# A change to a kernel

A Trainium2 kernel in raw Bass. Each change is traced through the code before it is run; then its result is given, and at the end why.

## The inputs

From the reference program:

~~~python
D_MODEL = 1024
BATCH = 1
SEQ = 512
DEPTH = 1
CHUNK = 64
EPS = 1e-6
ADA_PARTS = 6
M_HEADS = 4
M_HEAD_DIM = 256
M_WIDTH = M_HEADS * M_HEAD_DIM
CONV_WIDTH = 4
F_BIAS_LO = 3.0
F_BIAS_HI = 6.0
D_HEADS = 4
D_QK_DIM = 128
D_V_DIM = 2 * D_QK_DIM
D_QK_WIDTH = D_HEADS * 2 * D_QK_DIM
D_V_WIDTH = D_HEADS * D_V_DIM
Q_BLOCK = 128
IN_WIDTH = 2 * M_WIDTH + M_WIDTH + M_WIDTH + 2 * M_HEADS + 2 * D_QK_WIDTH + D_V_WIDTH + 2 * D_MODEL
P_HEADS = 8
N_KEYS = 128
N_EXPERTS = N_KEYS * N_KEYS
P_TOPK = 16
P_QUERY_DIM = 256
P_HALF = P_QUERY_DIM // 2
P_TOKEN_BLOCK = 128
kernel_name = "hybrid_mlstm_diffattn_peer_block"
_drawn_inputs = setup_inputs
def setup_inputs(seed: int = 0) -> dict:
    key = jax.random.key(seed)
    ks = jax.random.split(key, 26)
    f32 = jnp.float32
    def nrm(k, shape, scale):
        return jax.random.normal(k, shape, f32) * scale
    def gain(k, width):
        return 1.0 + nrm(k, (DEPTH, width), 0.05)
    f_bias = jnp.linspace(F_BIAS_LO, F_BIAS_HI, M_HEADS, dtype=f32)
    b_if = jnp.concatenate([nrm(ks[9], (DEPTH, M_HEADS), 0.1),
                            f_bias + nrm(ks[10], (DEPTH, M_HEADS), 0.1)], axis=-1)
    return {
        "x": nrm(ks[0], (BATCH, SEQ, D_MODEL), 1.0),
        "c": nrm(ks[1], (BATCH, D_MODEL), 1.0),
        "w_ada": nrm(ks[2], (DEPTH, D_MODEL, ADA_PARTS * D_MODEL), 0.5 * D_MODEL ** -0.5),
        "b_ada": nrm(ks[3], (DEPTH, ADA_PARTS * D_MODEL), 0.01),
        "g_pre_mix": gain(ks[4], D_MODEL),
        "g_post_mix": gain(ks[5], D_MODEL),
        "g_pre_ffn": gain(ks[6], D_MODEL),
        "g_post_ffn": gain(ks[7], D_MODEL),
        "w_in": nrm(ks[8], (DEPTH, D_MODEL, IN_WIDTH), D_MODEL ** -0.5),
        "b_if": b_if,
        "conv_w": nrm(ks[11], (DEPTH, CONV_WIDTH, 2 * M_WIDTH), CONV_WIDTH ** -0.5),
        "conv_b": nrm(ks[12], (DEPTH, 2 * M_WIDTH), 0.01),
        "m_head_gain": gain(ks[13], M_WIDTH),
        "lam_q1": nrm(ks[14], (DEPTH, D_QK_DIM), 0.1),
        "lam_k1": nrm(ks[15], (DEPTH, D_QK_DIM), 0.1),
        "lam_q2": nrm(ks[16], (DEPTH, D_QK_DIM), 0.1),
        "lam_k2": nrm(ks[17], (DEPTH, D_QK_DIM), 0.1),
        "d_head_gain": gain(ks[18], D_V_WIDTH),
        "w_br_m": nrm(ks[19], (DEPTH, M_WIDTH, D_MODEL), M_WIDTH ** -0.5),
        "w_br_d": nrm(ks[20], (DEPTH, D_V_WIDTH, D_MODEL), D_V_WIDTH ** -0.5),
        "w_out": nrm(ks[21], (DEPTH, D_MODEL, D_MODEL), D_MODEL ** -0.5),
        "w_query": nrm(ks[22], (DEPTH, D_MODEL, P_HEADS * P_QUERY_DIM), D_MODEL ** -0.5),
        "sub_keys": nrm(ks[23], (DEPTH, P_HEADS, 2, N_KEYS, P_HALF), P_HALF ** -0.5),
        "expert_u": nrm(ks[24], (DEPTH, N_EXPERTS, D_MODEL), D_MODEL ** -0.5),
        "expert_v": nrm(ks[25], (DEPTH, N_EXPERTS, D_MODEL), (P_HEADS * P_TOPK) ** -0.5),
    }
def setup_inputs(seed=0):
    import zlib
    import numpy as np
    out = dict(_drawn_inputs(seed))
    spreads = {}
    factors = {'g_post_ffn': 4.135, 'conv_b': 7.845}
    for name, (base, spread) in spreads.items():
        noise = np.random.default_rng([zlib.crc32(name.encode()), seed]).standard_normal(out[name].shape)
        drawn = base * np.exp(spread * noise) if base else spread * noise
        out[name] = jnp.asarray(drawn.astype(out[name].dtype))
    for name, factor in factors.items():
        out[name] = (out[name] * factor).astype(out[name].dtype)
    return out
~~~

## The kernel

This version passes the check below. Parts that the changes do not touch are left out, as marked.

~~~python
import math
from contextlib import ExitStack
import numpy as np
import concourse.bass as bass
# ... lines 5 to 10 stand in the diff
AX_X = mybir.AxisListType.X
P = 128
D = 1024
T = 512
KD = D // P
NT = T // P
EPS = 1e-6
HEADS = 4
DH = 256
DQK = 128
CHUNK = 64
CONV = 4
PH = 8
NK = 128
TOPK = 16
HALVES = 2
GC = 256
LAM_INIT = 0.8 - 0.6 * math.exp(-0.3 * 0)
NEG = -3.0e38
C_QK, C_MV, C_MO, C_IF = 0, 2 * D, 3 * D, 4 * D
C_DQ = C_IF + 2 * HEADS
C_DV, C_GM, C_GD = C_DQ + 2 * D, C_DQ + 3 * D, C_DQ + 4 * D
R_BADA, R_GPREMIX, R_GPOSTMIX, R_GPREFFN, R_GPOSTFFN, R_CONVB, R_C, NROWS_A = 0, 48, 56, 64, 72, 80, 96, 104
R_CONVW, R_MGAIN, R_DGAIN, NROWS_B = 0, 64, 72, 80
def wait(eng, sem, value):
    if isinstance(value, int) and value <= 0:
        return
    eng.wait_ge(sem, value)
def pairs(eng, count, peel, peel_last=False):
    first, end = int(peel), count - int(peel_last)
    if peel:
        yield 0
    if end == first + 1:
# ... lines 44 to 47 left out
    if peel_last and count > first:
        yield count - 1
# ... lines 50 to 52 left out
class Alloc:
# ... lines 54 to 61 left out
    def sb(self, name, shape, dt=F32):
        return self.stack.enter_context(self.nc.sbuf_tensor(f"{self.tag}_{name}", shape, dt))
    def ps(self, name, shape, dt=F32):
        return self.stack.enter_context(self.nc.psum_tensor(f"{self.tag}_{name}", shape, dt))
# ... lines 66 to 89 left out
def head_block(nc, con, slots, A, x_src, hi, lo):
    pairs_of, by_pe = [(p, KD // 2 + p) for p in range(KD // 2)], (0, 1, 2, 3)
    order = [g for pair in pairs_of for g in pair]
    with Alloc(nc, "head") as al:
# ... lines 94 to 100 left out
        row = [al.sb(f"row{i}", [1, GC]) for i in range(2)]
# ... lines 102 to 110 left out
        rows_in, rows_b_in, consts, cols_ready, silu_ready = map(
# ... lines 112 to 116 left out
        acc_step, summed_up, ada_done, scale_done, lam_in, lam_prod, lam_sum, lam_exp, lam_done = map(
            al.sem, ("acc_step", "summed_up", "ada_done", "scale_done", "lam_in", "lam_prod", "lam_sum", "lam_exp",
                     "lam_done"))
        summed, meaned, powed, normed, turned, modded, hi_done, lo_done, row_done, row_kept = map(
# ... lines 121 to 126 left out
        def _(sp):
# ... lines 128 to 148 left out
            for half, sems in enumerate(([landed[g] for g in order[-2:]], late)):
                ks = slice(half * KD // 2, (half + 1) * KD // 2)
# ... lines 151 to 155 left out
        def _(pool):
# ... lines 157 to 160 left out
            pool.iota(con.iota[:], pattern=[[1, P]], base=0, channel_multiplier=0,
# ... lines 162 to 165 left out
            pool.affine_select(out=con.sel[:], in_=con.sel[:], compare_op=ALU.is_equal, fill=0.0, base=0,
# ... lines 167 to 170 left out
        def _(pe):
# ... lines 172 to 185 left out
            def turn_columns(g):
                if g in by_pe:
                    i = in_turn.index(g)
                    pe.wait_ge(row_kept, i + 1)
                    src, one, inner = row[i % 2], con.ones[0:1, 0:1], slice(0, 1)
                else:
                    i = vec.index(g)
                    pe.wait_ge(acc_step, KD * (i + 1))
                    src, one, inner = acc[i % 2], con.ones[:, 0:1], slice(0, P)
# ... lines 195 to 222 left out
        def _(act):
# ... lines 224 to 231 left out
            for p, pair in enumerate(pairs_of):
                for g in pair:
                    if g in by_pe:
# ... lines 235 to 237 left out
                        act.activation(row[n_pe % 2][:], ps_row[n_pe % 2][0:1, 0:GC], ACT.Copy).then_inc(row_kept, 1)
# ... lines 239 to 251 left out
        def _(dve):
# ... lines 253 to 260 left out
            def low(k):
                dve.wait_ge(modded, k + 1)
                dve.wait_ge(hi_done, k + 1)
                dve.tensor_tensor(lo[:, k], h[:, k % HBUF], as_f32(hi[:, k]), ALU.subtract).then_inc(lo_done, 1)
            i, turned_at = 0, []
            for p, pair in enumerate(pairs_of):
# ... lines 267 to 280 left out
                ks = slice(2 * p, 2 * p + 2)
# ... lines 282 to 296 left out
            dve.scalar_tensor_tensor(out=con.lam[:], in0=esum[:, 0:1], scalar=LAM_INIT, in1=esum[:, 1:2],
                                     op0=ALU.add, op1=ALU.subtract).then_inc(lam_done, 1)
# ... lines 299 to 311 left out
def project_block(nc, tag, slots, sections, make, ada=None, following=None, split_first=False):
    with Alloc(nc, tag) as al:
        raw, landed, base = slots.raw, slots.landed, 16 * slots.loads
        whi, wlo = slots.whi, slots.wlo
        before = 0 if split_first else 1
# ... lines 317 to 320 left out
        al.freed = freed
        empty_vector, empty_scalar = make(al)
        if ada:
# ... lines 324 to 327 left out
            ada_in, acc_step, summed_up, ada_done = map(al.sem, ("ada_in", "acc_step", "summed_up", "ada_done"))
# ... lines 329 to 334 left out
        parts = [slice(k, k + 2) for k in range(0, KD, 2)]
# ... lines 336 to 362 left out
        def _(pool):
            for kind, groups, load, operand, gb, ub, per in plan:
                for it in pairs(pool, groups // 2, gb == 0):
                    for s in range(2):
# ... lines 367 to 369 left out
                        pool.tensor_tensor(wlo[s][:], raw[s][:], as_f32(whi[s][:]), ALU.subtract).then_inc(w_lo, 1)
            if following:
                pool.wait_ge(w_hi, g0 + 1 - before)
                pool.tensor_tensor(wlo[0][:], raw[0][:], as_f32(whi[0][:]), ALU.subtract).then_inc(w_lo, 1)
        @block.tensor
        def _(pe):
            for kind, groups, load, operand, gb, ub, per in plan:
                for it in pairs(pe, groups // 2, gb == 0):
                    for s in range(2):
# ... lines 379 to 382 left out
                        for c in range(per):
# ... lines 384 to 386 left out
                            for k in range(KD):
# ... lines 388 to 392 left out
                                if kind != "N":
                                    cs = slice(c * P, (c + 1) * P)
# ... lines 395 to 397 left out
                                else:
                                    ts = slice(c * P, (c + 1) * P)
# ... lines 400 to 432 left out
        def _(dve):
            if split_first:
                dve.wait_ge(landed[0], base + 16)
            for n, part in enumerate(parts if split_first else ()):
# ... lines 437 to 439 left out
                dve.tensor_tensor(wlo[0][:, part], raw[0][:, part], as_f32(whi[0][:, part]),
                                  ALU.subtract).then_inc(lo_sem, 1)
# ... lines 442 to 461 left out
class Aside:
    GROUPS, UNITS = 4, 8
    def __init__(self, al, slots, load, hT, dst, bank):
# ... lines 465 to 468 left out
        self.hi_done, self.lo_done, self.unit_done, self.unit_kept = map(
# ... lines 470 to 475 left out
    def split_hi(self, act, g, part):
        ks = slice(part * KD // 2, (part + 1) * KD // 2)
# ... lines 478 to 481 left out
    def split_lo(self, dve, g, part):
        ks = slice(part * KD // 2, (part + 1) * KD // 2)
        dve.wait_ge(self.hi_done, 2 * (g - 1) + part + 1)
        dve.tensor_tensor(self.wlo[g % 2][:, ks], self.slots.raw[g % 2][:, ks], as_f32(self.whi[g % 2][:, ks]),
                          ALU.subtract).then_inc(self.lo_done, 1)
    def products(self, pe, u, quarter):
        g, s, cs = u // 2, u // 2 % 2, slice(u % 2 * P, (u % 2 + 1) * P)
# ... lines 489 to 545 left out
def mlstm_block(nc, con, slots, load, hT, sg, following, qk, v, out_gate, pre, y_hi, y_lo):
# ... lines 547 to 557 left out
    with Alloc(nc, "mlstm") as al:
# ... lines 559 to 575 left out
        (act_pre, dve_pre, ones_done, cols_t, col_done, floor_done, gb_done, ex_done, ee_done, mask_done, s_done,
         pt_done, pv_done, den_done, cell_done, ss_done, ms_done, pow_done, y_done, tr_done, tmp_done, hi_done,
         lo_done) = map(al.sem, (
# ... lines 579 to 685 left out
        def _(dve):
            dve.wait_ge(act_pre, 3)
            dve.scalar_tensor_tensor(out=lf, in0=gates[:, 1], scalar=0.0, in1=logf, op0=ALU.min,
                                     op1=ALU.subtract).then_inc(dve_pre, 1)
# ... lines 690 to 693 left out
            dve.tensor_tensor(a[:], gates[:, 0], fsum[:], ALU.subtract).then_inc(dve_pre, 1)
# ... lines 695 to 697 left out
            dve.scalar_tensor_tensor(out=nm[:], in0=fsum[:], scalar=-1.0, in1=g[:], op0=ALU.mult,
                                     op1=ALU.subtract).then_inc(dve_pre, 1)
# ... lines 700 to 704 left out
            def exponents(n):
# ... lines 706 to 709 left out
                dve.tensor_scalar(ex[n % 2][:, 0:w], gb[:, h, i * P:T], a_col[:, i, h:h + 1], 0.0, ALU.subtract,
# ... lines 711 to 736 left out
            for n in range(N + LATE):
# ... lines 738 to 758 left out
                for h in behind(n, LATE):
                    for c in range(2):
                        dve.wait_ge(hi_done, 2 * h + c + 1)
                        dve.tensor_tensor(y_lo[:, 2 * h + c], tmp[:, c], as_f32(y_hi[:, 2 * h + c]),
                                          ALU.subtract).then_inc(lo_done, 1)
                for h in behind(n, 0):
                    cells(h)
def gated_branch_block(nc, tag, slots, load, y, sg, merged, following, m_hl=None, ada=None):
    def make(al):
        prod = [al.sb(f"prod{i}", [P, T]) for i in range(2)]
        added, m_hi_done, m_lo_done, sig_done = map(al.sem, ("added", "m_hi_done", "m_lo_done", "sig_done"))
        def vector(dve, units_of, units):
            for sec, it, s, c, u, bank, freed in units_of:
# ... lines 772 to 776 left out
                else:
# ... lines 778 to 784 left out
                    dve.tensor_tensor(m_hl[1][:, ch], prod[c][:], as_f32(m_hl[0][:, ch]),
                                      ALU.subtract).then_inc(m_lo_done, 1)
# ... lines 787 to 812 left out
def attention_block(nc, con, slots, load, hT, sg, following, qk, v, y_hi, y_lo):
# ... lines 814 to 823 left out
    with Alloc(nc, "attn") as al:
# ... lines 825 to 835 left out
        (s_done, masked, max_done, nb_done, p_done, rs_done, w_done, p1_done, a_done, at_done, awt_done, o_done,
         ss_done, ms_done, pow_done, y_done, tr_done, hi_done, lo_done) = map(al.sem, (
# ... lines 838 to 923 left out
        def _(dve):
# ... lines 925 to 935 left out
            def weights(n):
# ... lines 937 to 945 left out
                dve.scalar_tensor_tensor(out=aw[:, 0:w], in0=p[n % 2][0][:, 0:w], scalar=rs[n % 2][:, 0:1],
                                         in1=p1w[:, 0:w], op0=ALU.mult, op1=ALU.subtract).then_inc(a_done, 1)
# ... lines 948 to 958 left out
            for n in range(N + 3):
# ... lines 960 to 969 left out
                for h, c in ended(n - 1):
                    dve.wait_ge(hi_done, 2 * h + c + 1)
                    gain = con.cols_b[:, R_DGAIN + 2 * h + c:R_DGAIN + 2 * h + c + 1]
                    dve.scalar_tensor_tensor(out=y_lo[:, 2 * h + c], in0=ps_y[:], scalar=gain,
                                             in1=as_f32(y_hi[:, 2 * h + c]), op0=ALU.mult,
                                             op1=ALU.subtract).then_inc(lo_done, 1)
# ... lines 976 to 989 left out
def middle_block(nc, con, x_src, y, x1, hi, lo):
    with Alloc(nc, "mid") as al:
# ... lines 992 to 1004 left out
        (diag_done, spread, row_done, ss_done, ms_done, pow_done, yg_done, sum_done, stored, normed, turned, modded,
         hi_done, even_lo, odd_lo) = map(al.sem, (
             "diag_done", "spread", "row_done", "ss_done", "ms_done", "pow_done", "yg_done", "sum_done", "stored",
# ... lines 1008 to 1018 left out
        def _(act):
# ... lines 1020 to 1022 left out
            def keep_row(row, k):
                act.wait_ge(spread, k + 1)
                act.activation(row[:, k % KD * P:(k % KD + 1) * P], ps[k % 2][:], ACT.Copy).then_inc(row_done, 1)
# ... lines 1026 to 1044 left out
        def _(pool):
# ... lines 1046 to 1048 left out
            for k in range(1, KD, 2):
                pool.wait_ge(hi_done, k + 1)
                pool.tensor_tensor(lo[:, k], h[:, k % HBUF], as_f32(hi[:, k]), ALU.subtract).then_inc(odd_lo, 1)
        @block.tensor
        def _(pe):
# ... lines 1054 to 1056 left out
            for k in range(2 * KD):
                pe.wait_ge(diag_done, k + 1)
                wait(pe, row_done, k - 1)
                pe.matmul(ps[k % 2][:], con.ones[:], diag[k % 2][:], start=True, stop=True).then_inc(spread, 1)
# ... lines 1061 to 1071 left out
        def _(dve):
            def diagonal(col, k):
                wait(dve, spread, k - 1)
# ... lines 1075 to 1098 left out
            for k in range(KD):
                dve.wait_ge(modded, k + 1)
                dve.tensor_copy(hi[:, k], h[:, k % HBUF]).then_inc(hi_done, 1)
                if k % 2 == 0:
                    dve.wait_ge(hi_done, k + 1)
                    dve.tensor_tensor(lo[:, k], h[:, k % HBUF], as_f32(hi[:, k]), ALU.subtract).then_inc(even_lo, 1)
class Consts:
    def __init__(self, al):
        self.ident, self.ones = al.sb("ident", [P, P]), al.sb("ones", [P, P])
        self.iota, self.pow_half = al.sb("iota", [P, P]), al.sb("pow_half", [P, 8])
# ... lines 1109 to 1117 left out
def mixer(nc, con, slots, A, hT, x1):
    x, w = A["x"].rearrange("b s d -> (b s) d"), A["w_in"][0]
    w_br_m, w_br_d = w_group(A["w_br_m"][0], 0), w_group(A["w_br_d"][0], 0)
    with Alloc(nc, "mix") as al:
        merged, sg = al.sb("merged", [P, KD, T]), al.sb("sg", [P, KD, T])
        with Alloc(nc, "pre") as ap:
            out_gate, pre = merged, ap.sb("pre", [P, HEADS, T])
            with Alloc(nc, "m_in") as ai:
                qk, v = ai.sb("qk", [P, 2 * KD, T]), ai.sb("v", [P, NT, HEADS, DH + 1])
# ... lines 1127 to 1133 left out
        with Alloc(nc, "d_in") as ai:
            qk, v = ai.sb("qk", [P, 2 * KD, T]), ai.sb("v", [P, NT, HEADS, DH + 1])
# ... lines 1136 to 1157 left out
U_RING, R_STEPS, G_STEPS, G_TOK = 4, 12, 16, 8
TD = T - P
ND = TD // P
SLOTS = PH * TOPK
ROWS = 4
NEXP = NK
class Routing:
    def __init__(self, ai, store):
        flat = store.rearrange("p a b -> p (a b)")
        self.taken = 0
        def part(shape, dt=F32):
            size = shape[0] * shape[1]
# ... lines 1170 to 1173 left out
            return ap.rearrange("p (a b) -> p a b", b=shape[1])
        self.top = [part([HC, TOPK]) for t in range(NT)]
        self.ix = [part([HC, TOPK], U32) for t in range(NT)]
        self.sc = [part([NT * HALVES, NK]) for i in range(2)]
        self.struck = part([NT * HALVES, NK])
        self.kept, self.found, self.searched = map(ai.sem, ("kept", "found", "searched"))
    def search(self, dve, h, piece):
        sc, struck, lo8, hi8 = self.sc[h % 2], self.struck, slice(0, 8), slice(8, 16)
# ... lines 1182 to 1210 left out
def query_block(nc, con, slots, ring, A, hT, qry, keys, rt, uhi, ulo, cut_hi, cut_lo):
    with Alloc(nc, "query") as al:
# ... lines 1213 to 1215 left out
        keys_t = al.sb("keys_t", [P, HC, NK])
        bank = [al.ps(f"bank{i}", [P, T]) for i in range(4)]
        ps = [al.ps(f"ps{i}", [P, 4, NK]) for i in range(4)]
        freed = [al.sem(f"freed{i}") for i in range(4)]
        keys_in, w_hi, w_lo, units, turned, keys_kept, scored = map(al.sem, (
# ... lines 1221 to 1224 left out
        def _(sp):
            for i in range(2):
                half = A["sub_keys"][0][i * PH // 2:(i + 1) * PH // 2]
                sp.dma_start(keys[i], half.rearrange("h c n d -> n (h c) d")).then_inc(keys_in, 16)
# ... lines 1229 to 1235 left out
        def _(pool):
            for g in range(1, PH):
                pool.wait_ge(w_hi, g)
                pool.tensor_tensor(wlo[g % 2][:], raw[g % 2][:], as_f32(whi[g % 2][:]), ALU.subtract).then_inc(w_lo, 1)
        @block.tensor
        def _(pe):
            def group(g):
# ... lines 1243 to 1245 left out
                for c in range(2):
                    b = (2 * g + c) % 4
                    wait(pe, freed[b], g // 2)
                    cs, i = slice(c * P, (c + 1) * P), 0
# ... lines 1250 to 1266 left out
            for q in range(4):
                for m in range(4):
                    mm = pe.transpose(ps[q][:, m, :], keys[q // 2][:, 4 * (q % 2) + m, :], con.ident[:])
# ... lines 1270 to 1277 left out
        def _(act):
# ... lines 1279 to 1284 left out
            for g in range(PH):
# ... lines 1286 to 1295 left out
                if g == PH - 2:
                    act.wait_ge(ring.u_in[0], 16)
                    act.activation(uhi[0][:], ring.tile[0].rearrange("p (k n) -> p k n", k=KD), ACT.Copy).then_inc(cut_hi, 1)
            keep_scores(PH - 1)
        @block.vector
        def _(dve):
# ... lines 1302 to 1308 left out
            dve.tensor_tensor(ulo[0][:], ring.tile[0].rearrange("p (k n) -> p k n", k=KD), as_f32(uhi[0][:]),
                              ALU.subtract).then_inc(cut_lo, 1)
class Gathered:
    def __init__(self, al):
# ... lines 1313 to 1317 left out
        self.idx_done, self.dot_done, self.raw_done, self.coef_done, self.acc_done = map(
# ... lines 1319 to 1343 left out
            dve.tensor_scalar(self.acc[:], v, self.coef[:, 0:1], None, ALU.mult).then_inc(self.acc_done, 1)
        else:
            dve.wait_ge(self.acc_done, r)
            dve.scalar_tensor_tensor(out=self.acc[:], in0=v, scalar=self.coef[:, r:r + 1], in1=self.acc[:],
                                     op0=ALU.mult, op1=ALU.add).then_inc(self.acc_done, 1)
PAIR_BLOCKS = (0, 0, 1, 16), (16, 1, 4, 8), (40, 4, 8, 4), (56, 8, 16, 1)
PAIRS = 64
N_SEARCH = LATE_HEADS * PIECES
N_ROUTE = N_SEARCH + NT * R_STEPS
N_MID, N_HOT = 4, TD // G_TOK
N_HOT0 = N_ROUTE + N_MID
N_TAIL = NEXP - N_HOT0 - N_HOT
LAST_FLUSH = [N_HOT0 + N_HOT + 4 * (i + 1) for i in range(4)]
def slots_of_steps():
    inside = [[] for n in range(NEXP)]
    r = 0
    for n in range(N_SEARCH + R_STEPS + 4, NEXP):
        if (n < N_ROUTE and n % 4 == 0) or N_ROUTE <= n < N_HOT0 or (N_HOT0 <= n < N_HOT0 + N_HOT and n % 2 == 0) or (n >= N_HOT0 + N_HOT and n % 4 != 3):
            inside[n].append(r)
            r += 1
    outside = [[] for n in range(NEXP)]
    left, over = SLOTS - r, NEXP - 8
    for n in range(over):
        if (n + 1) * left // over > n * left // over:
            outside[n].append(r)
            r += 1
    assert r == SLOTS
    return inside, outside
IN_AT, OUT_AT = slots_of_steps()
RING = U_RING
G_RUN = 4 * 8 * G_TOK
def experts_block(nc, con, ring, hot, hot_all, stage, early, got, rt, A, hT, acts, gmat, x1, dst, vhi, vlo, cut_hi, cut_lo):
    u = A["expert_u"]
    with Alloc(nc, "xin") as al:
        raw, landed = ring.tile, ring.u_in
        cut_of = [x.rearrange("p (k n) -> p k n", k=KD) for x in raw]
        uhi, ulo, act_t, slot, gsum, ginv = early
        spare, taken = stage[1][:].rearrange("p a b -> p (a b)"), [0]
        def part(shape, dt=F32):
            size = shape[0] * shape[1]
            ap = spare[:, taken[0]:taken[0] + size]
            taken[0] += size
            if dt != F32:
                ap = ap.bitcast(dt)
            return ap.rearrange("p (a b) -> p a b", b=shape[1])
        cand, cand2 = part([PH, PAIRS]), part([PH, PAIRS])
        pick = [part([SLOTS, TOPK]) for c in range(2)]
        ixf = [part([HC, TOPK]) for i in range(2)]
        best, bpos, eg, ge = part([PH, TOPK]), part([PH, TOPK], U32), part([PH, TOPK]), part([PH, TOPK])
        shifted = [part([PH, TOPK], U32) for i in range(3)]
# ... lines 1394 to 1400 stand in the diff
        kept, ranked, picked = [al.sem(f"kept{i}") for i in range(4)], al.sem("ranked"), al.sem("picked")
# ... lines 1402 to 1411 stand in the diff
        x = al.sb("x", [P, NT, D])
# ... lines 1413 to 1419 stand in the diff
        (vhi_done, vlo_done, wt_done, whi_done, wlo_done, used, x_in, ss_done, chain_done, pow_done, yg_done, dve_sum,
         pool_sum, stored, ss0_done, ms0_done, pow0_done, y0_done, sum0_done) = map(al.sem, (
             "vhi_done", "vlo_done", "wt_done", "whi_done", "wlo_done", "used", "x_in", "ss_done", "chain_done",
             "pow_done", "yg_done", "dve_sum", "pool_sum", "stored", "ss0_done", "ms0_done", "pow0_done", "y0_done",
             "sum0_done"))
        END = NEXP - 7
        block = al.block()
        assert N_TAIL > 0 and N_TAIL % 4 == 0
        STAGES, RANKS = 10, 9
        @block.sync
        def _(sp):
            def every(n):
                if n >= 4:
                    sp.wait_ge(lo_done, n - 3)
                    sp.dma_start(raw[n % U_RING], u[n * P:(n + 1) * P, :]).then_inc(landed[n % U_RING], 16)
                    sp.wait_ge(gelu_done, n - 3)
                    sp.dma_start(acts[(n - 4) * P:(n - 3) * P, :], act_t[n % 4][:]).then_inc(kept[n % 4], 16)
            def gates(gi, q):
                if q >= 12:
                    flush(gi, 0, q - 12)
                if 4 <= q < 8 and gi > 0:
                    flush(gi - 1, 1, q - 4)
            def flush(gi, h, piece):
                rows, some = slice(piece * NK // 4, (piece + 1) * NK // 4), slice(piece * NK // 16, (piece + 1) * NK // 16)
                sp.wait_ge(staged, 2 * (G_STEPS * gi + 8 * h + 8))
                sp.dma_start(gmat[some, 2 * gi + h].rearrange("g j x -> j g x"),
                             stage[h][:, rows, :].rearrange("p (g i) t -> p g (i t)", i=4)).then_inc(flushed[h], 16)
            for n in range(NEXP):
                every(n)
                if N_HOT0 <= n < N_HOT0 + N_HOT:
                    gates((n - N_HOT0) // G_STEPS, (n - N_HOT0) % G_STEPS)
                elif n in LAST_FLUSH:
                    flush(N_HOT // G_STEPS - 1, 1, LAST_FLUSH.index(n))
            sp.wait_ge(g_done, 2 * N_HOT)
            for h in range(2):
                sp.wait_ge(flushed[h], 64 * (N_HOT // G_STEPS))
            sp.dma_start(g4[0], gmat[0].rearrange("b j x -> j b x")).then_inc(g_in[0], 16)
            for n in range(NEXP, NEXP + 4):
                m, rows = n - NEXP, slice((n - NEXP) * P, (n - NEXP + 1) * P)
# ... lines 1459 to 1463 left out
                sp.dma_start(acts[(n - 4) * P:(n - 3) * P, :], act_t[n % 4][:]).then_inc(kept[n % 4], 16)
            for i in range(4):
                sp.wait_ge(kept[i], 16 * NEXP // 4)
            sp.dma_start(g4[1], gmat[1].rearrange("b j x -> j b x")).then_inc(g_in[1], 16)
            for n in range(RING, NEXP):
                s, rows = n % RING, slice(n * P, (n + 1) * P)
# ... lines 1470 to 1473 left out
                if s == RING - 1 and n + 1 < NEXP:
                    k = (n + 1) // RING
                    sp.dma_start(g4[k % 2], gmat[k].rearrange("b j x -> j b x")).then_inc(g_in[k % 2], 16)
                if n == NEXP // 2:
                    for t in range(NT):
                        sp.dma_start(x[:, t], x1[t * P:(t + 1) * P, :]).then_inc(x_in, 16)
            sp.wait_ge(sum0_done, 1)
            sp.dma_start(dst[0:P, :], x[:, 0]).then_inc(stored, 16)
            for t in range(ND):
                sp.wait_ge(dve_sum, t + 1)
                sp.wait_ge(pool_sum, t + 1)
                sp.dma_start(dst[(t + 1) * P:(t + 2) * P, :], x[:, t + 1]).then_inc(stored, 16)
            sp.wait_ge(stored, 16 * NT)
        @block.tensor
        def _(pe):
            def every(n, s):
                pe.wait_ge(lo_done, n + 1)
                wait(pe, gelu_done, n - 1)
                i = 0
                for k in range(KD):
                    for a, m in ((uhi, hT[0]), (uhi, hT[1]), (ulo, hT[0])):
                        mm = pe.matmul(ps_u[s % 2][:, 0:TD], a[s % 2][:, k, :], m[:, k, P:T], start=(i == 0),
                                       stop=(i == 3 * KD - 1))
                        i += 1
                mm.then_inc(u_done, 1)
            def turn_slots(tt):
                pe.wait_ge(keys_done, 2 * tt + 2)
                pe.wait_ge(chosen, STAGES * (tt + 1))
                wait(pe, slots_done, tt - 1)
                for i, src in enumerate((key[0], key[1], gate[tt % 2])):
                    mm = pe.transpose(ps_g[0][:, i, :], flat(src), con.ident[:])
                mm.then_inc(slots_t, 1)
            def gates(gi, q):
                m = G_STEPS * gi + q
                pe.wait_ge(hot_done, m + 1)
# ... lines 1509 to 1516 stand in the diff
                if n in (N_SEARCH + 2 * R_STEPS + 1, N_SEARCH + 3 * R_STEPS + 1):
                    turn_slots((n - N_SEARCH) // R_STEPS - 1)
            turn_slots(NT - 1)
            pe.wait_ge(slots_done, ND)
            for gi in pairs(pe, N_HOT // G_STEPS, True):
                for q in range(G_STEPS):
                    every(N_HOT0 + G_STEPS * gi + q, q)
                    gates(gi, q)
            for it in pairs(pe, N_TAIL // 4, False, True):
                for s in range(4):
                    every(N_HOT0 + N_HOT + 4 * it + s, s)
            for it in pairs(pe, NEXP // RING, True, True):
                for s in range(RING):
                    n = RING * it + s
                    first, last = isinstance(n, int) and n == 0, isinstance(n, int) and n == NEXP - 1
                    pe.wait_ge(vlo_done, n + 1)
                    pe.wait_ge(wlo_done, n + 1)
                    for t in range(ND):
                        ts = slice(t * P, (t + 1) * P)
                        for i, (w, m) in enumerate(((whi, vhi), (whi, vlo), (wlo, vhi))):
                            for h in range(2):
                                mm = pe.matmul(out[t][h][:], w[s][:, ts], m[s][:, h * 512:(h + 1) * 512],
                                               start=(first and i == 0), stop=(last and i == 2))
                    mm.then_inc(used, 1)
        @block.scalar
        def _(act):
            def cut(n):
                act.wait_ge(landed[n % U_RING], 16 * (n // U_RING + 1))
                wait(act, u_done, n - 1)
                act.activation(uhi[n % 2][:], cut_of[n % U_RING], ACT.Copy).then_inc(hi_done, 1)
            def every(n):
                if n < NEXP - 1:
# ... lines 1549 to 1554 left out
                act.activation(act_t[n % 4][:], ps_u[n % 2][:, 0:TD], ACT.Gelu).then_inc(gelu_done, 1)
            def gates(gi, q):
                m = G_STEPS * gi + q
                for b in range(2):
                    act.wait_ge(g_done, 2 * m + b + 1)
                    if q % 8 == 0 and b == 0:
                        wait(act, flushed[q // 8], 64 * gi)
                    t0 = (q % 8) * G_TOK + 4 * b
                    act.activation(stage[q // 8][:, :, t0:t0 + 4], ps_g[b].rearrange("p t i -> p i t"),
                                   ACT.Copy).then_inc(staged, 1)
# ... lines 1565 to 1573 left out
            for n in range(NEXP):
                s = n % RING
                act.wait_ge(v_in[s], 16 * (n // RING + 1))
                wait(act, used, n - RING + 1)
# ... lines 1578 to 1608 left out
        def _(dve):
            def cut(n):
                dve.wait_ge(hi_done, n + 1)
                dve.tensor_tensor(ulo[n % 2][:], cut_of[n % U_RING], as_f32(uhi[n % 2][:]), ALU.subtract).then_inc(lo_done, 1)
            def at(tt, k):
                dve.wait_ge(chosen, STAGES * tt + k)
            def top8(out, src, tt, k, count):
                for x in range(count):
# ... lines 1617 to 1619 left out
            def where(out, vals, src, tt, k, count):
                for x in range(count):
# ... lines 1622 to 1624 left out
            def strike(out, vals, src, tt, k, count):
                for x in range(count):
# ... lines 1627 to 1629 left out
            lo8, hi8 = slice(0, 8), slice(8, 16)
            c_of, c2_of = (lambda x: cand[:, x, :]), (lambda x: cand2[:, x, :])
            def route(tt, s):
                if s == 0:
# ... lines 1634 to 1638 left out
                    for at0, a0, a1, b1 in PAIR_BLOCKS:
                        shape = [P, PH, a1 - a0, b1]
                        op = dve.tensor_tensor(
                            cand[:, :, at0:at0 + (a1 - a0) * b1].rearrange("p h (a b) -> p h a b", b=b1),
                            t4[:, :, 0, a0:a1].unsqueeze(3).to_broadcast(shape),
                            t4[:, :, 1, 0:b1].unsqueeze(2).to_broadcast(shape), ALU.add)
# ... lines 1645 to 1651 left out
                elif s == 3:
                    top8(lambda x: best[:, x, hi8], c2_of, tt, 6, PH)
                    wait(dve, exp_done, tt)
                    dve.tensor_tensor(eg, best, best[:, :, 0:1].to_broadcast([P, PH, TOPK]),
                                      ALU.subtract).then_inc(sub_done, 1)
                elif s == 4:
                    where(lambda x: bpos[:, x, hi8], lambda x: best[:, x, hi8], c2_of, tt, 7, PH)
                    dve.wait_ge(exp_done, tt + 1)
                    dve.tensor_reduce(gsum[:], ge, AX_X, ALU.add).then_inc(chosen, 1)
                    at(tt, 8)
                    dve.reciprocal(ginv[:], gsum[:]).then_inc(sum_inv, 1)
                    dve.wait_ge(sum_inv, tt + 1)
                    dve.tensor_tensor(gate0 if tt == 0 else gate[tt % 2], ge,
                                      ginv[:].unsqueeze(2).to_broadcast([P, PH, TOPK]), ALU.mult).then_inc(chosen, 1)
                elif s == 5:
                    pair_ranks(tt)
                elif s in (6, 8):
                    c = (s - 6) // 2
                    at(tt, 10)
                    opts = con.iota[:, 0:TOPK].unsqueeze(1).to_broadcast([P, SLOTS, TOPK])
                    mine = flat(rank[c]).unsqueeze(2).to_broadcast([P, SLOTS, TOPK])
                    dve.tensor_tensor(pick[c], mine, opts, ALU.is_equal).then_inc(is_rank, 1)
                elif s in (7, 9):
                    c = (s - 7) // 2
                    dve.wait_ge(is_rank, HALVES * tt + c + 1)
                    p4 = pick[c].rearrange("p (h k) a -> p h k a", h=PH)
                    nums = ixf[tt % 2].rearrange("p (h c) k -> p h c k", c=2)[:, :, c, :].unsqueeze(2).to_broadcast(
                        [P, PH, TOPK, TOPK])
                    dve.tensor_tensor(p4, p4, nums, ALU.mult).then_inc(picked, 1)
                else:
# ... lines 1682 to 1687 left out
                    dve.tensor_reduce(flat(key[c]), pick[c], AX_X, ALU.add).then_inc(keys_done, 1)
                    if tt == 0 and c == 1:
                        dve.wait_ge(keys_done, 2)
                        dve.scalar_tensor_tensor(out=got.idx[:], in0=flat(key[0]), scalar=float(NK), in1=flat(key[1]),
                                                 op0=ALU.mult, op1=ALU.add).then_inc(got.idx_done, 1)
            def pair_ranks(tt):
                def done(k):
                    dve.wait_ge(ranked, RANKS * tt + k)
                for n, bits in enumerate((4, 3, 2)):
                    op = dve.tensor_single_scalar(shifted[n], bpos, bits, ALU.logical_shift_right)
                op.then_inc(ranked, 1)
                done(1)
                dve.scalar_tensor_tensor(out=rank[0], in0=shifted[1], scalar=-1.0, in1=shifted[0], op0=ALU.add,
                                         op1=ALU.max).then_inc(ranked, 1)
                done(2)
                dve.scalar_tensor_tensor(out=rank[0], in0=shifted[2], scalar=-6.0, in1=rank[0], op0=ALU.add,
                                         op1=ALU.max).then_inc(ranked, 1)
                done(3)
                dve.scalar_tensor_tensor(out=rank[0], in0=bpos, scalar=-48.0, in1=rank[0], op0=ALU.add,
                                         op1=ALU.max).then_inc(ranked, 1)
                done(4)
                dve.tensor_scalar(rank[1], rank[0], 1.0, 8.0, ALU.add, ALU.mult).then_inc(ranked, 1)
                dve.tensor_scalar(eg, rank[0], 6.0, None, ALU.add).then_inc(ranked, 1)
                done(6)
                dve.scalar_tensor_tensor(out=rank[1], in0=rank[0], scalar=16.0, in1=rank[1], op0=ALU.mult,
                                         op1=ALU.min).then_inc(ranked, 1)
                done(7)
                dve.scalar_tensor_tensor(out=rank[1], in0=eg, scalar=4.0, in1=rank[1], op0=ALU.mult,
                                         op1=ALU.min).then_inc(ranked, 1)
                done(8)
                dve.scalar_tensor_tensor(out=rank[1], in0=rank[0], scalar=48.0, in1=rank[1], op0=ALU.add,
                                         op1=ALU.min).then_inc(ranked, 1)
                done(9)
# ... lines 1721 to 1741 stand in the diff
                if n < NEXP - 1:
                    cut(n + 1)
                if n < N_SEARCH:
                    rt.search(dve, PH - LATE_HEADS + n // PIECES, n % PIECES)
                elif n < N_ROUTE:
                    route((n - N_SEARCH) // R_STEPS, (n - N_SEARCH) % R_STEPS)
                for r in IN_AT[n - 1] if n else []:
                    got.add(dve, r)
                for r in IN_AT[n]:
                    got.dot(dve, r, con.h0[:])
            dve.wait_ge(flushed[1], 64 * (N_HOT // G_STEPS))
            for n in range(NEXP):
                s = n % RING
                dve.wait_ge(a_in[s], 16 * (n // RING + 1))
                dve.wait_ge(g_in[n // RING % 2], 16 * (n // RING // 2 + 1))
                wait(dve, wlo_done, n - 1)
                blocks = lambda ap: ap.rearrange("p (b t) -> p b t", t=8 * G_TOK)
                dve.tensor_tensor(blocks(wt[n % 2][:]), blocks(a[s]), g4[n // RING % 2][:, :, s * 64:(s + 1) * 64],
                                  ALU.mult).then_inc(wt_done, 1)
                dve.wait_ge(vhi_done, n + 1)
                dve.tensor_tensor(vlo[s][:], v[s], as_f32(vhi[s][:]), ALU.subtract).then_inc(vlo_done, 1)
                dve.wait_ge(whi_done, n + 1)
                dve.tensor_tensor(wlo[s][:], wt[n % 2][:], as_f32(whi[s][:]), ALU.subtract).then_inc(wlo_done, 1)
                for r in OUT_AT[n - 1] if n else IN_AT[NEXP - 1]:
                    got.add(dve, r)
                for r in OUT_AT[n]:
                    got.dot(dve, r, con.h0[:])
                if n == END + 1:
                    dve.wait_ge(ss0_done, 1)
                    dve.tensor_scalar(ms0[:], ss0[:], 1.0 / D, EPS, ALU.mult, ALU.add).then_inc(ms0_done, 1)
                if n == END + 2:
                    dve.wait_ge(pow0_done, 1)
# ... lines 1774 to 1779 left out
                    dve.tensor_tensor(x[:, 0], x[:, 0], got.acc[:], ALU.add).then_inc(sum0_done, 1)
            dve.wait_ge(ss_done, 2 * ND)
            ss3 = ss[:].rearrange("p (t h) -> p t h", h=2)
            dve.tensor_tensor(ssum[:].unsqueeze(2), ss3[:, :, 0:1], ss3[:, :, 1:2], ALU.add).then_inc(chain_done, 1)
            dve.wait_ge(chain_done, 1)
            dve.tensor_scalar(ms[:], ssum[:], 1.0 / D, EPS, ALU.mult, ALU.add).then_inc(chain_done, 1)
            dve.wait_ge(pow_done, 1)
            for m in range(2 * ND):
                t, half = m // 2, slice(m % 2 * 512, (m % 2 + 1) * 512)
                if m % 2:
                    wait(dve, pool_sum, t - 1)
                dve.scalar_tensor_tensor(out=yg[m % 4][:], in0=out[t][m % 2][:], scalar=rstd[:, t:t + 1],
                                         in1=con.row_b[:, half], op0=ALU.mult, op1=ALU.mult).then_inc(yg_done, 1)
                if m % 2 == 0:
                    dve.wait_ge(yg_done, m + 1)
                    dve.tensor_tensor(x[:, t + 1, half], x[:, t + 1, half], yg[m % 4][:], ALU.add).then_inc(dve_sum, 1)
def experts(nc, con, slots, ring, A, hT, x1, acts, gmat, out):
    with Alloc(nc, "over_s") as av:
        stage1 = av.sb("stage1", [P, NK, 8 * G_TOK])
    with Alloc(nc, "over_v") as av:
        vhi, vlo = [[av.sb(f"{n}{i}", [P, D], F32R) for i in range(RING)] for n in ("vhi", "vlo")]
    with Alloc(nc, "experts") as al:
        al.sb("rounded", [P, 8 * D])
        cut_hi, cut_lo = al.sem("cut_hi"), al.sem("cut_lo")
        hot_all = al.sb("hot", [P, 4 * G_TOK * NK])[:]
        hot = [hot_all[:, i * G_TOK * NK:(i + 1) * G_TOK * NK].rearrange("p (t n) -> p t n", n=NK) for i in range(4)]
        got = Gathered(al)
        with Alloc(nc, "in") as ai:
            stage = [ai.sb("stage0", [P, NK, 8 * G_TOK])]
            rt = Routing(al, stage[0][:])
            uhi, ulo = [[ai.sb(f"{n}{i}", [P, KD, P], F32R) for i in range(2)] for n in ("uhi", "ulo")]
            qry = got.rows[:].rearrange("p a n -> p (a n)").rearrange("p (c t) -> p c t", t=T)
            query_block(nc, con, slots, ring, A, hT, qry, hot[0:2], rt, uhi, ulo, cut_hi, cut_lo)
            stage.append(stage1)
            act_t, slot = [[ai.sb(f"{n}{i}", [P, TD]) for i in range(c)] for n, c in (("act", 4), ("slot", 3))]
            gsum, ginv = ai.sb("gsum", [P, PH]), ai.sb("ginv", [P, PH])
            early = uhi, ulo, act_t, slot, gsum, ginv
        experts_block(nc, con, ring, hot, hot_all, stage, early, got, rt, A, hT, acts, gmat, x1, out, vhi, vlo, cut_hi,
                      cut_lo)
def build_program(nc, A, out):
    Alloc.sems = []
    x1 = nc.dram_tensor("x1_scratch", (T, D), F32, kind="Internal").ap()
    acts = nc.dram_tensor("act_scratch", (NK * NK, TD), F32, kind="Internal").ap()
    gmat = nc.dram_tensor("gate_scratch", (NK // 4, TD // (8 * G_TOK), NK, G_RUN), F32, kind="Internal").ap()
    with Alloc(nc, "con") as al:
        con = Consts(al)
        hT = al.sb("h_hi", [P, KD, T], F32R), al.sb("h_lo", [P, KD, T], F32R)
        slots = Slots(al)
        with Alloc(nc, "weights") as aw:
            slots.rounded(aw)
            head_block(nc, con, slots, A, A["x"].rearrange("b s d -> (b s) d"), *hT)
            mixer(nc, con, slots, A, hT, x1)
        ring = Ring(al, slots)
        experts(nc, con, slots, ring, A, hT, x1, acts, gmat, out.rearrange("b s d -> (b s) d"))
NAMES = ["x", "c", "w_ada", "b_ada", "g_pre_mix", "g_post_mix", "g_pre_ffn", "g_post_ffn", "w_in", "b_if", "conv_w",
         "conv_b", "m_head_gain", "lam_q1", "lam_k1", "lam_q2", "lam_k2", "d_head_gain", "w_br_m", "w_br_d", "w_out",
         "w_query", "sub_keys", "expert_u", "expert_v"]
def kernel(**inputs):
    import concourse.bacc as bacc
    from concourse.bass_utils import run_bass_kernel_spmd
    nc = bacc.Bacc("TRN2", target_bir_lowering=False, num_devices=1)
    arrays, views = {}, {}
    for name in NAMES:
        a = np.asarray(inputs[name])
        if name == "expert_u":
            a = a.reshape(NK, NK, KD, P).transpose(0, 3, 2, 1).reshape(NK * P, KD * NK)
        if name == "w_ada":
            a = a.reshape(KD, P, -1, GC).transpose(2, 1, 0, 3).reshape(-1, P, KD * GC)
        a = np.ascontiguousarray(a)
        arrays[f"in_{name}"] = a
        views[name] = nc.dram_tensor(f"in_{name}", a.shape, mybir.dt.from_np(a.dtype), kind="ExternalInput").ap()
    rows = np.ascontiguousarray(np.asarray(inputs["expert_u"])[0])
    arrays["in_expert_rows"] = rows
    views["expert_rows"] = nc.dram_tensor("in_expert_rows", rows.shape, mybir.dt.from_np(rows.dtype),
                                          kind="ExternalInput").ap()
    out = nc.dram_tensor("out", inputs["x"].shape, F32, kind="ExternalOutput").ap()
# ... lines 1856 to 1858 left out
~~~

## The check

Each version is built for the chip and then run in the instruction-level simulator with its race detector on. The run must end, and the outputs must be finite and agree with the reference within bounds. A version can fail by a data race, a semaphore race, a deadlock, NaN or inf, wrong values, a read of memory that it has not written, or a refusal by the build. The simulator fills memory that was never written with NaN and refuses most reads of bytes that still belong to an earlier tile.

## Change 1, to the kernel above

~~~diff
--- before.py
+++ after.py
@@ -5,6 +5,7 @@
 from concourse import mybir
 F32 = mybir.dt.float32
 F32R = mybir.dt.float32r
+BF16 = mybir.dt.bfloat16
 U32 = mybir.dt.uint32
 ALU = mybir.AluOpType
 ACT = mybir.ActivationFunctionType
@@ -1394,7 +1395,10 @@
         rank, key, gate = [[part([PH, TOPK]) for c in range(2)] for n in range(3)]
         gate0 = got.gate[:].rearrange("p (h k) -> p h k", h=PH)
         flat = lambda ap: ap.rearrange("p h k -> p (h k)")
-        hot_j, hot_i = hot[0:2], hot[2:4]
+        eighths = lambda ap: ap.rearrange("p (n t) -> p n t", t=G_TOK)
+        halves_of = lambda ap, count: [eighths(ap.bitcast(BF16)[:, i * G_TOK * NK:(i + 1) * G_TOK * NK]) for i in range(count)]
+        made = halves_of(hot_all, 8)
+        hot_j, hot_i = made[0:2], [made[2 + 3 * i:5 + 3 * i] for i in range(2)]
         ps_u = [al.ps(f"ps_u{i}", [P, 512]) for i in range(2)]
         out = [[al.ps(f"out{t}{h}", [P, 512]) for h in range(2)] for t in range(ND)]
         ps_g = [out[ND - 1][b][:].rearrange("p (k n) -> p k n", n=NK) for b in range(2)]
@@ -1402,10 +1406,10 @@
         flushed = [al.sem(f"flushed{i}") for i in range(2)]
         hi_done, lo_done = cut_hi, cut_lo
         (u_done, gelu_done, chosen, exp_done, sub_done, pool_step, keys_done,
-         slots_t, slots_done, hot_done, g_done, staged, sum_inv, is_rank, is_row) = map(al.sem, (
+         slots_t, slots_done, hot_done, g_done, staged, sum_inv, is_rank, is_row, spread, cut16) = map(al.sem, (
              "u_done", "gelu_done", "chosen", "exp_done", "sub_done",
              "pool_step", "keys_done", "slots_t", "slots_done", "hot_done", "g_done", "staged", "sum_inv", "is_rank",
-             "is_row"))
+             "is_row", "spread", "cut16"))
         whi, wlo = [[al.sb(f"{n}{i}", [P, TD], F32R) for i in range(RING)] for n in ("whi", "wlo")]
         wt, yg = [al.sb(f"wt{i}", [P, TD]) for i in range(2)], [al.sb(f"yg{i}", [P, 512]) for i in range(4)]
         junk, rest = al.sb("junk", [P, D]), al.sb("rest", [P, 5 * 256])
@@ -1413,7 +1417,11 @@
         v, vexp, v_in = ring.tile, A["expert_v"][0], ring.v_in
         a_in, g_in = [al.sem(f"a_in{i}") for i in range(RING)], [al.sem(f"g_in{i}") for i in range(2)]
         blocks_of_g = lambda ap: ap.rearrange("p (b x) -> p b x", x=G_RUN)
-        g4 = [blocks_of_g(hot_all[:, 0:RING * TD]), blocks_of_g(al.sb("g4", [P, RING * TD])[:])]
+        g4_own = al.sb("g4", [P, RING * TD])[:]
+        g4 = [blocks_of_g(hot_all[:, 0:RING * TD]), blocks_of_g(g4_own)]
+        *row, keys8 = halves_of(g4_own, 3)
+        slot16 = [slot[n // 2][:].bitcast(BF16)[:, n % 2 * TD:(n % 2 + 1) * TD] for n in range(5)]
+        left = slot[2][:, TD // 2:TD // 2 + P]
         a = [hot_all[:, (RING + i) * TD:(RING + i + 1) * TD] for i in range(RING)]
         ss, ssum, ms, rstd = [al.sb(n, [P, 2 * ND if n == "ss" else ND]) for n in ("ss", "ssum", "ms", "rstd")]
         ss0, ms0, rstd0 = [al.sb(n, [P, 1]) for n in ("ss0", "ms0", "rstd0")]
@@ -1509,8 +1517,9 @@
                 for b in range(2):
                     wait(pe, staged, 2 * m + b - 1)
                     for k in range(4):
-                        mm = pe.matmul(ps_g[b][:, k, :], hot_j[q % 2][:, 4 * b + k, :], hot_i[q % 2][:, 4 * b + k, :],
-                                       start=True, stop=True)
+                        for x in range(3):
+                            mm = pe.matmul(ps_g[b][:, k, :], hot_j[q % 2][:, :, 4 * b + k], hot_i[q % 2][x][:, :, 4 * b + k],
+                                           start=(x == 0), stop=(x == 2))
                     mm.then_inc(g_done, 1)
             for n in range(N_HOT0):
                 every(n, n)
@@ -1721,21 +1730,31 @@
                 dve.tensor_tensor(rank[1], bpos, rank[1], ALU.subtract).then_inc(chosen, 1)
             def copy_slots(tt):
                 dve.wait_ge(slots_t, tt)
+                some = slice((tt - 1) * P, tt * P)
                 for i in range(3):
-                    op = dve.tensor_copy(slot[i][:, (tt - 1) * P:tt * P], ps_g[0][:, i, :])
-                op.then_inc(slots_done, 1)
+                    op = dve.tensor_copy(slot16[i][:, some], ps_g[0][:, i, :])
+                op.then_inc(cut16, 1)
+                dve.wait_ge(cut16, 3 * (tt - 1) + 1)
+                dve.tensor_tensor(left, ps_g[0][:, 2, :], slot16[2][:, some], ALU.subtract).then_inc(cut16, 1)
+                dve.wait_ge(cut16, 3 * (tt - 1) + 2)
+                dve.tensor_copy(slot16[3][:, some], left).then_inc(cut16, 1)
+                dve.wait_ge(cut16, 3 * (tt - 1) + 3)
+                dve.tensor_tensor(slot16[4][:, some], left, slot16[3][:, some], ALU.subtract).then_inc(slots_done, 1)
             def gates(m):
                 wait(dve, g_done, 2 * (m - 1))
-                shape = [P, G_TOK, NK]
-                keys = con.iota[:].unsqueeze(1).to_broadcast(shape)
-                i_s, j_s, g_s = [slot[x][:, m * G_TOK:(m + 1) * G_TOK].unsqueeze(2).to_broadcast(shape) for x in range(3)]
-                dve.tensor_tensor(hot_i[m % 2], keys, i_s, ALU.is_equal).then_inc(is_row, 1)
-                dve.tensor_tensor(hot_j[m % 2], keys, j_s, ALU.is_equal)
+                i_s, j_s, *g_s = [slot16[x][:, m * G_TOK:(m + 1) * G_TOK].unsqueeze(1).to_broadcast([P, NK, G_TOK])
+                                  for x in range(5)]
+                dve.tensor_tensor(row[m % 2], keys8, i_s, ALU.is_equal).then_inc(is_row, 1)
+                dve.tensor_tensor(hot_j[m % 2], keys8, j_s, ALU.is_equal)
                 dve.wait_ge(is_row, m + 1)
-                dve.tensor_tensor(hot_i[m % 2], hot_i[m % 2], g_s, ALU.mult).then_inc(hot_done, 1)
+                for x in range(3):
+                    op = dve.tensor_tensor(hot_i[m % 2][x], row[m % 2], g_s[x], ALU.mult)
+                op.then_inc(hot_done, 1)
+            dve.tensor_copy(keys8, con.iota[:].unsqueeze(2).to_broadcast([P, NK, G_TOK])).then_inc(spread, 1)
             for n in range(NEXP):
                 if n == N_HOT0:
                     copy_slots(NT - 1)
+                    dve.wait_ge(spread, 1)
                     dve.wait_ge(slots_done, ND)
                 if N_HOT0 <= n < N_HOT0 + N_HOT:
                     gates(n - N_HOT0)
~~~

### Trace

1. Hunks in order.
 - Header: adds `BF16`.
 - Views: `hot_all` (4096 fp32 per partition) is recut as eight bf16 tiles of 1024. `hot_j` takes two and `hot_i` two triples.
 - Semaphores: `spread` and `cut16` are added.
 - Scratch: `g4_own` stays [P, 1536] fp32 at the same place among the allocations and gains views `row[0]`, `row[1]`, `keys8`. `slot` gains five bf16 views and `left`.
 - Tensor: each `ps_g[b][:, k, :]` gets three accumulating matmuls instead of one.
 - Vector: `copy_slots` splits the gate into three bf16 parts, `gates` builds one-hots through `row` and `keys8`, and a copy into `keys8` precedes the main loop.

2. Do the recut views fit? `hot_all` is 4·8·128 = 4096 fp32 = 8192 bf16 = 8·1024. The triples are `made[2:5]` and `made[5:8]`. `g4_own` is 4·384 = 1536 fp32 = 3072 bf16 = 3·1024, so `row` holds two and `keys8` the third. All counts are exact.

3. Do the `slot` views overlap one another? TD is 384, and each `slot` tile is 1536 bytes. `slot16[0]` and `slot16[1]` fill `slot[0]`, and `slot16[2]` and `slot16[3]` fill `slot[1]`. `slot16[4]` is bytes 0 to 768 of `slot[2]`. `left` is fp32 columns 192 to 320, bytes 768 to 1280. They are disjoint.

4. Counts in `copy_slots`, tt = 1: the copies give `cut16` 1, `left` gives 2, the second part gives 3, and the third part raises `slots_done`. For tt = 2 the waits are 4, 5, 6, and for tt = 3 they are 7, 8, 9. Each dependent read has its wait. `ps_g[0]` is reused only after `wait(pe, slots_done, tt - 1)`, and `slots_done` comes after the last PSUM read. The counts agree.

5. Does the three-term accumulation break inside one bank? Each `start=(x == 0)` clears the bits of the whole bank on the written quadrants, as the Trainium skill's PSUM page says, but not the data. The group of k is complete before k+1 starts, so no open group loses its bits. This closes.

6. Is `hot_i` overwritten too early? `gates(m)` waits for `g_done` at 2(m-1), which means step m-2 has finished both halves. For m = 0 and 1 nothing earlier used the tile. For m = 2 the wait is 2, so step 0 is done. For m = 47 it is 92, so step 45 is done. The `row` read is behind `is_row` at m+1. This closes too.

7. Which bytes does `g4_own` occupy? The "in" allocator hands out `stage0`, `uhi`, `ulo`, `act_t`, `slot`, `gsum`, `ginv`, and its `with` ends before `experts_block(...)` is called. "xin" therefore starts at the same base, while `early` still carries the old tiles as live buffers. The allocator does reuse freed space in this way: "over_s" and "over_v" rely on it to place `stage1` and `vhi`/`vlo` on `rounded`.

8. The sums, in bytes per partition from that base.
 - "in": `stage0` is 128·64·4 = 32768, so 0 to 32768. `uhi` and `ulo` are four tiles of 4096, up to 49152. `act_t` is 4·1536 = 6144, so 49152 to 55296. `slot` is 55296 to 59904. The query block's own tiles were freed before `act_t` was taken.
 - "xin": `whi` and `wlo` take 12288, `wt` 3072 to 15360, `yg` 8192 to 23552, `junk` 4096 to 27648, `rest` 5120 to 32768, `x` 16384 to 49152, and `g4` 6144 to 55296.
 - `g4_own` therefore lies exactly on the four `act_t` tiles. The fit of `rest` to 32768 and of `x` to `uhi`/`ulo` shows that the overlay is laid out by hand.

9. How did the code before stay correct? Its only early use of the second `g4` buffer was the load `sp.dma_start(g4[1], gmat[1]...)`, issued after `sp.wait_ge(kept[i], 16 * NEXP // 4)` for all i, so every store out of `act_t` had landed. The change uses those bytes while `act_t` is live.

10. Who touches them now? `act.activation(act_t[n % 4][:], ..., ACT.Gelu)` writes for every n below 128, and SP stores `act_t[n % 4]` to `acts`. In `g4_own`, `row[0]` is bytes 0 to 2048 (all of `act_t[0]`, part of `act_t[1]`), `row[1]` is 2048 to 4096, and `keys8` is 4096 to 6144 (part of `act_t[2]`, all of `act_t[3]`).

11. Is the early `keys8` copy ordered against the Gelu? For n = 2, ScalarE's Gelu follows `u_done`, whose matmul waits for `lo_done` 3, and VectorE issues that after the copy. So that pair is probably ordered, but the Gelu then overwrites `keys8`: the constant is lost. `dve.wait_ge(spread, 1)` does not restore it.

12. At the first hot step, n = N_HOT0, is there an order? N_HOT is 48 and `N_TAIL % 4 == 0`, so N_HOT0 is a multiple of 4 and ScalarE writes `act_t[0]` for that n. That Gelu needs `u_done` N_HOT0+1, hence only `lo_done` N_HOT0+1, which `cut` already supplied one VectorE step before. `gates(0)` then writes `row[0]` over the same bytes. Its waits are `g_done` (nothing at m = 0) and `is_row`. Neither names `gelu_done` or `kept`, and `slots_done` is older. The `row[0]` write is unordered with the Gelu write and with the store that reads it.

13. The reads of `keys8` meet the Gelus into `act_t[2]` and `act_t[3]` the same way. Values would also be ruined: keys read as activation bits, and activations in `acts` replaced by one-hots.

14. Remaining operands: bf16 matmul inputs into fp32 PSUM are legal. Key indices up to 127 are exact in bf16. The VectorE ops have at most one PSUM input. No other fault was found.

15. Weighing: the overlay is certain from the sizes. The missing order is met at N_HOT0 at the latest, in every schedule, before the ruined values reach the output. A detector of unordered accesses should report it first, and wrong values or NaN would come second. The forecast is a data race between the new `row`/`keys8` uses on VectorE and the `act_t` writes and stores.

Verdict before the run: it fails with a data race (chance of passing: 4 in 100).

### Result

The version read memory that it had not written, or went out of bounds.

~~~text
RuntimeError: Attempt to read data for sbuf tensor xin_g4 (id: 183) accessed memory that's potentially conflicting with
  - in_act2 (line 64, 
~~~

## Trying a fix

Steps 7 to 13 found this fault. The message's `xin_g4` is step 8's `g4_own`, and `in_act2` is `act_t[2]`, bytes 3072 to 4608 of it. `keys8`, bytes 4096 to 6144, meets that range. The message is cut after line 64. Both `row` tiles and `keys8` need other bytes.

~~~diff
--- before.py
+++ after.py
@@ -1420,5 +1420,6 @@
         g4_own = al.sb("g4", [P, RING * TD])[:]
         g4 = [blocks_of_g(hot_all[:, 0:RING * TD]), blocks_of_g(g4_own)]
-        *row, keys8 = halves_of(g4_own, 3)
+        keys16 = slot[2][:].bitcast(BF16)[:, TD + 2 * P:TD + 3 * P]
+        keys8 = keys16.unsqueeze(2).to_broadcast([P, NK, G_TOK])
         slot16 = [slot[n // 2][:].bitcast(BF16)[:, n % 2 * TD:(n % 2 + 1) * TD] for n in range(5)]
         left = slot[2][:, TD // 2:TD // 2 + P]
@@ -1745,11 +1746,11 @@
                 i_s, j_s, *g_s = [slot16[x][:, m * G_TOK:(m + 1) * G_TOK].unsqueeze(1).to_broadcast([P, NK, G_TOK])
                                   for x in range(5)]
-                dve.tensor_tensor(row[m % 2], keys8, i_s, ALU.is_equal).then_inc(is_row, 1)
+                dve.tensor_tensor(hot_i[m % 2][2], keys8, i_s, ALU.is_equal).then_inc(is_row, 1)
                 dve.tensor_tensor(hot_j[m % 2], keys8, j_s, ALU.is_equal)
                 dve.wait_ge(is_row, m + 1)
                 for x in range(3):
-                    op = dve.tensor_tensor(hot_i[m % 2][x], row[m % 2], g_s[x], ALU.mult)
+                    op = dve.tensor_tensor(hot_i[m % 2][x], hot_i[m % 2][2], g_s[x], ALU.mult)
                 op.then_inc(hot_done, 1)
-            dve.tensor_copy(keys8, con.iota[:].unsqueeze(2).to_broadcast([P, NK, G_TOK])).then_inc(spread, 1)
+            dve.tensor_copy(keys16, con.iota[:]).then_inc(spread, 1)
             for n in range(NEXP):
                 if n == N_HOT0:
~~~

`g4_own` is now used only by the late loads and the VectorE products that read them. The 128 bf16 keys fill bytes 1280 to 1536 of `slot[2]`, beyond `left`. The row one-hot lives in the third part's tile, already guarded by `g_done`; the first two products read it before the third overwrites it in place. No space is added. Risks are the same-engine write after reads, and a second fault in the bf16 splitting or strided matmul operands that the first one hid. Chance of passing: 83 in 100.

The patched version passed the check.

The pass confirms that moving the row one-hot and the keys off `act_t` cures the fault; the two moves were not tested apart, and the patched version was not run on a chip. It adds no wait. It gives up the separate `row` tiles and the keys spread out eightfold: `keys8` is now a broadcast view of 128 bf16 values, as the fp32 keys were before the change. The three-part gate and the bf16 matmuls stay.

## Why change 1 failed

The deciding rule is the check's own: most reads of bytes that still belong to an earlier tile are refused. Once one Gelu has claimed part of a constant that is copied only once, the first `gates` cannot read it. Before the change, `g4[1]` was first loaded after the waits on all four `kept`. A chip would be harmed: the printed code lets Gelu overwrite the constant in the same bytes.

The trace in hindsight. The fault was found in steps 7 to 13; step 15 failed in ranking it. "A detector of unordered accesses should report it first" was assumed without weighing the check's own sentence that the simulator "refuses most reads of bytes that still belong to an earlier tile". Step 11 had already shown "the constant is lost". In the printed code the first instruction of `gates` reads `keys8` and writes `row[0]` at once, so a refused read could come no later than the race of step 12, and needed no particular timing.

The race of step 12 stands by the code but was not the report; the patched version lacks it, since neither the row one-hot nor the keys lie on `act_t`. Step 12's "only" is too strong, without effect on its result: the matmul of N_HOT0 also follows `pe.wait_ge(slots_done, ND)`, which orders it after `copy_slots` but not after `gates(0)`. Step 6 is false in "nothing earlier used the tile": `query_block` is given `hot[0:2]` as `keys`, and those bytes hold `hot_j` and the first two tiles of `hot_i[0]`. This did no harm, since `query_block` is called and left before `experts_block`.

To carry over. When a change starts using a buffer earlier than before, add up the addresses against tiles still live from a closed allocator. If the bytes coincide, under this check a read of the other tile's bytes can be refused before any race is reported.
